# A change to a kernel

A Trainium2 kernel in raw Bass. Each change is traced through the code before it is run; then its result is given, and at the end why.

## The inputs

From the reference program:

~~~python
D_MODEL = 1024
BATCH = 1
SEQ = 256
DEPTH = 2
CONV_WIDTH = D_MODEL // 2
CONV_GROUPS = 8
CONV_KERNEL = 31
N_HEADS = 8
HEAD_DIM = 64
N_KV_HEADS = 2
GQA = N_HEADS // N_KV_HEADS
ATTN_WIDTH = N_HEADS * HEAD_DIM
KV_WIDTH = N_KV_HEADS * HEAD_DIM
MIX_WIDTH = CONV_WIDTH + ATTN_WIDTH
N_BRANCH = 3
IN_WIDTH = 2 * CONV_WIDTH + ATTN_WIDTH + 6 * KV_WIDTH + N_HEADS * N_BRANCH
CMP_BLOCK = 32
CMP_STRIDE = 16
CMP_HIDDEN = 256
SEL_BLOCK = 64
SEL_TOPK = 8
WINDOW = 512
Q_BLOCK = 128
FORCE_BONUS = 1e4
NEG_INF = -1e30
D_FF = 2816
N_EXPERTS = 8
TOP_K = 2
D_FF_EXPERT = 3584
N_DENSE = (DEPTH + 1) // 2
N_MOE = DEPTH // 2
EPS = 1e-6
kernel_name = "hymba_conformer_nsa_moe_block"
_drawn_inputs = setup_inputs
def setup_inputs(seed: int = 0) -> dict:
    key = jax.random.key(seed)
    ks = jax.random.split(key, 32)
    def nrm(k, shape, scale):
        return jax.random.normal(k, shape, jnp.float32) * scale
    L, Dh = DEPTH, HEAD_DIM
    return {
        "x": nrm(ks[0], (BATCH, SEQ, D_MODEL), 1.0),
        "attn_norm_g": 1.0 + nrm(ks[1], (L, D_MODEL), 0.02),
        "w_in": nrm(ks[2], (L, D_MODEL, IN_WIDTH), D_MODEL ** -0.5),
        "conv_dw_w": nrm(ks[3], (L, CONV_KERNEL, CONV_WIDTH), CONV_KERNEL ** -0.5),
        "conv_dw_b": nrm(ks[4], (L, CONV_WIDTH), 0.02),
        "conv_ln_g": 1.0 + nrm(ks[5], (L, CONV_WIDTH), 0.02),
        "conv_ln_b": nrm(ks[6], (L, CONV_WIDTH), 0.02),
        "q_norm_g": 1.0 + nrm(ks[7], (L, Dh), 0.02),
        "k_norm_g": 1.0 + nrm(ks[8], (L, N_BRANCH, Dh), 0.02),
        "cmp_pos_k": nrm(ks[9], (L, CMP_BLOCK, Dh), 0.1),
        "cmp_pos_v": nrm(ks[10], (L, CMP_BLOCK, Dh), 0.1),
        "cmp_k_w1": nrm(ks[11], (L, CMP_BLOCK * Dh, CMP_HIDDEN), (CMP_BLOCK * Dh) ** -0.5),
        "cmp_k_b1": nrm(ks[12], (L, CMP_HIDDEN), 0.02),
        "cmp_k_w2": nrm(ks[13], (L, CMP_HIDDEN, Dh), CMP_HIDDEN ** -0.5),
        "cmp_k_b2": nrm(ks[14], (L, Dh), 0.02),
        "cmp_v_w1": nrm(ks[15], (L, CMP_BLOCK * Dh, CMP_HIDDEN), (CMP_BLOCK * Dh) ** -0.5),
        "cmp_v_b1": nrm(ks[16], (L, CMP_HIDDEN), 0.02),
        "cmp_v_w2": nrm(ks[17], (L, CMP_HIDDEN, Dh), CMP_HIDDEN ** -0.5),
        "cmp_v_b2": nrm(ks[18], (L, Dh), 0.02),
        "w_out": nrm(ks[19], (L, MIX_WIDTH, D_MODEL), MIX_WIDTH ** -0.5),
        "ffn_norm_g": 1.0 + nrm(ks[20], (L, D_MODEL), 0.02),
        "dense_w1": nrm(ks[21], (N_DENSE, D_MODEL, D_FF), D_MODEL ** -0.5),
        "dense_w3": nrm(ks[22], (N_DENSE, D_MODEL, D_FF), D_MODEL ** -0.5),
        "dense_w2": nrm(ks[23], (N_DENSE, D_FF, D_MODEL), D_FF ** -0.5),
        "router_w": nrm(ks[24], (N_MOE, D_MODEL, N_EXPERTS), D_MODEL ** -0.5),
        "moe_w1": nrm(ks[25], (N_MOE, N_EXPERTS, D_MODEL, D_FF_EXPERT), D_MODEL ** -0.5),
        "moe_w3": nrm(ks[26], (N_MOE, N_EXPERTS, D_MODEL, D_FF_EXPERT), D_MODEL ** -0.5),
        "moe_w2": nrm(ks[27], (N_MOE, N_EXPERTS, D_FF_EXPERT, D_MODEL), D_FF_EXPERT ** -0.5),
    }
def setup_inputs(seed=0):
    import zlib
    import numpy as np
    out = dict(_drawn_inputs(seed))
    spreads = {}
    factors = {'q_norm_g': 2.689,
     'k_norm_g': 4.149,
     'cmp_pos_k': 3.113,
     'cmp_k_b1': 8.0,
     'cmp_k_b2': 6.557,
     'cmp_v_b1': 2.822,
     'cmp_v_b2': 3.737}
    for name, (base, spread) in spreads.items():
        noise = np.random.default_rng([zlib.crc32(name.encode()), seed]).standard_normal(out[name].shape)
        drawn = base * np.exp(spread * noise) if base else spread * noise
        out[name] = __import__('jax').numpy.asarray(drawn.astype(out[name].dtype))
    for name, factor in factors.items():
        out[name] = (out[name] * factor).astype(out[name].dtype)
    return out
~~~

## The kernel

This version passes the check below. Parts that the changes do not touch are left out, as marked.

~~~python
from contextlib import ExitStack
import concourse.bass as bass
from concourse import mybir
P = 128
BANK = 512
ALU = mybir.AluOpType
ACT = mybir.ActivationFunctionType
F32 = mybir.dt.float32
F32R = mybir.dt.float32r
I32 = mybir.dt.int32
AX_X = mybir.AxisListType.X
NEG = -1e30
EPS = 1e-6
def hymba_trunk(nc, x, w_in, cmp_k_w1, cmp_v_w1, w_out, dense_w1, dense_w3, dense_w2,
                moe_w1, moe_w3, moe_w2, small, rows, router, out):
    S, D = x.shape
    L = w_in.shape[0]
    CONV = w_out.shape[1] // 2
    HD, KV, G = 64, 2, 4
# ... lines 20 to 22 left out
    NCMP = (S - CMP_BLOCK) // CMP_STRIDE + 1
    CPAD = 32
    MC = CPAD + NCMP
    HID = cmp_k_w1.shape[2]
# ... lines 27 to 29 left out
    KD = D // P
    NH = D // BANK
# ... lines 32 to 37 left out
    FCH = FE // BANK
    FB = BANK // P
# ... lines 40 to 42 left out
    col, at = {}, 0
# ... lines 44 to 48 left out
    SLOTS, SLOT, PIECE, RAW, SPLIT = 4, 8 * BANK, 4 * BANK, 7, 3
    DG = 2 * P
    NDG = FD // DG
# ... lines 52 to 70 left out
    RING, EXTRA, RING_AGAIN = 16, 2, 14
    FIRST_PARTS = (4, 5, 6, 7, 8, 9, 10, 11, 12, 13, 16, 17, 18, 19, 0, 1, 2, 3, 14, 15)
    ONCE = 4
    SUBS = (4, 3)
    BLOCKS = len(SUBS)
    CHUNK = tuple(sum(SUBS[:c]) for c in range(BLOCKS))
    assert sum(SUBS) == FCH
    HALF, QUARTER = P // 2, P // 4
    SHARED = tuple(((2, n * QUARTER, QUARTER, 0), (n, HALF, QUARTER, QUARTER), (n, 0, QUARTER, HALF),
                    (n, QUARTER, QUARTER, HALF + QUARTER)) for n in range(2))
    MIXED = (((0, 0, P, 0),), ((1, 0, HALF, 0), (2, 0, HALF, HALF)))
    PAIRED = (((0, 0, HALF, 0), (1, 0, HALF, HALF)),)
    WHOLE = (((0, 0, P, 0),), ((0, P, P, 0),))
    RANKS = ((0, 2, 3), (1, 4, 5), (6, 7))
    LANES = (SHARED, MIXED, PAIRED)
    TURNS = len(LANES)
    EARLY = tuple([("e1", 0, k, 0) for k in range(6)] + [("e3", 0, k, 0) for k in range(4)]
# ... lines 88 to 103 stand in the diff
        order = list(dict.fromkeys(key[:4] for key in uses(lanes)))
        return list(early) + [key for key in order if key not in early]
    def last_uses(lanes):
        return {key[:4]: n + 1 for n, key in enumerate(uses(lanes))}
    FETCH = [fetches(lanes, EARLY if t == 0 else ()) for t, lanes in enumerate(LANES)]
    FETCH_AGAIN = fetches(WHOLE, ())
    PART = [{key: m for m, key in enumerate(order)} for order in FETCH]
    PART_AGAIN = {key: m for m, key in enumerate(FETCH_AGAIN)}
    def phases(lanes, scattering, gathering, at):
        order = []
# ... lines 114 to 123 left out
    SIDE, at = [], 1
    for t, lanes in enumerate(LANES):
# ... lines 126 to 130 left out
        at = [0]
# ... lines 132 to 136 left out
    STEPS = tally([FCH * len(lanes) for lanes in LANES], FCH * len(WHOLE))
    OWN, FOUR = tally([len(lanes) for lanes in LANES], len(WHOLE)), tally([4] * TURNS, 4)
    COPIED = tally([2 * len(lanes) for lanes in LANES], 2 * len(WHOLE))
    SUMS = tally([2 * BLOCKS * len(lanes) for lanes in LANES], 2 * BLOCKS * len(WHOLE))
# ... lines 141 to 144 left out
        for t, lanes in enumerate(LANES):
# ... lines 146 to 161 left out
    with ctx:
# ... lines 163 to 179 left out
        ident = sb("ident", [P, P])
        before = sb("before", [P, P])
# ... lines 182 to 267 left out
        cpT = sq_[:, 0:NT * BANK].rearrange("p (i n) -> p i n", i=NT)
        attention_phase.close()
        def sb_d(name, shape, dt=F32):
            return dense_phase.enter_context(nc.sbuf_tensor(name, shape, dt))
        hT_hi, hT_lo = sb_d("hT_hi", [P, KD, S], F32R), sb_d("hT_lo", [P, KD, S], F32R)
        dact_hi, dact_lo = sb_d("dact_hi", [P, 2, 2, S], F32R), sb_d("dact_lo", [P, 2, 2, S], F32R)
        dsg, dact = sb_d("dsg", [P, 2, 2 * S]), sb_d("dact", [P, 2, 2 * S])
        dense_phase.close()
# ... lines 276 to 282 stand in the diff
        sel = sb_e("sel", [P, NT, 2 * P])
        selT = sb_e("selT", [P, 2, S])
        slot_weight = sb_e("slot_weight", [P, 2])
        key, rank, room, extra = sb_e("key", [P, E]), sb_e("rank", [P, E]), sb_e("room", [P, E]), sb_e("extra", [P, E])
        above, perm = sb_e("above", [P, E, E]), sb_e("perm", [P, E, E])
        moved = sb_e("moved", [P, NT, E, E])
        order_f, order_i = sb_e("order_f", [P, E]), sb_e("order_i", [P, E], I32)
        iota_x = sb_e("iota_x", [P, QUARTER + HALF])
# ... lines 291 to 293 left out
        bank = [ctx.enter_context(nc.psum_tensor(f"bank{b}", [P, BANK], F32)) for b in range(8)]
# ... lines 295 to 298 left out
        part_arrived = [sem(f"part{s}_arrived") for s in range(RING + ONCE)]
# ... lines 300 to 329 left out
        w_hi_ready, w_lo_ready, w_used = sem("w_hi_ready"), sem("w_lo_ready"), sem("w_used")
# ... lines 331 to 339 left out
        sg_ready, act_ready = sem("sg_ready"), sem("act_ready")
        actT_psum, actT_ready = sem("actT_psum"), sem("actT_ready")
        sel_ready, own_psum, own_ready = sem("sel_ready"), sem("own_psum"), sem("own_ready")
        xs_psum, xs_ready = sem("xs_psum"), sem("xs_ready")
        down_psum, summed, back_psum, added = sem("down_psum"), sem("summed"), sem("back_psum"), sem("added")
# ... lines 345 to 372 left out
        def last_read(key):
# ... lines 374 to 376 left out
            return {"win": (glu_psum, CC * (l + 1)) if c < 2 else (z_psum, 6 * l + Z_COUNT[c - 2][1]),
                    "cmp": (hid_psum, l + 1),
                    "wout": (wo_psum, 2 * NT * l + NH * (NT - 1) + c + 1)}[kind]
        def wait_slot(eng, kind, l, c):
            n = slot_of[kind, l, c]
            eng.wait_ge(slot_arrived[n % SLOTS], 16 * turn_of[kind, l, c])
        def wait_raw(eng, t):
# ... lines 384 to 390 stand in the diff
                home, at = scratch, s - 2 * SLOTS
            else:
                home, at = ring_more, s - 2 * SLOTS - 2 * SPLIT
            return home[:, at * PIECE:(at + 1) * PIECE]
        def nth(j, counts, n):
            at, again = counts
            return at[j] + n if isinstance(j, int) else j * again + (at[TURNS] + n)
        def used(j, lanes, key):
            return nth(j, USES, BASE + uses(lanes).index(key) + 1)
        def step(lanes, c, n, sub=0):
            return CHUNK[c] * len(lanes) + n * SUBS[c] + sub
        def sums(lanes, c, n):
            return 2 * (c * len(lanes) + n)
        def banks(j, what):
            return SIDES[SIDE[j][what] if isinstance(j, int) else SIDE_AGAIN[what]]
        def gather_banks(j):
            return SIDES[SIDE[j - 1]["xs"] if isinstance(j, int) and j > 0 else 0]
# ... lines 408 to 416 stand in the diff
            return nth(j, STEPS, step(lanes, c, n, SUBS[c] - 1) + 1)
        def all_sums(j, lanes, c, n):
            return nth(j, SUMS, sums(lanes, c, n) + 2)
        def part_place(j, key):
            return PLACE[PARTS[0][j] + PART[j][key]][0] if isinstance(j, int) else PART_AGAIN[key] % RING_AGAIN
        def wait_part(eng, j, key):
            if isinstance(j, int):
# ... lines 424 to 428 left out
        def rows_of(tile):
            return slice(tile[3], tile[3] + tile[2])
# ... lines 431 to 440 left out
        GLU_BANK = (0, 6, 7, 5)
        Z_COUNT, Z_BANK = ((5, 6), (1, 2), (3, 4)), ((0, 5), (2, 1), (4, 3))
        MEAN_BANK, VAR_BANK, DEV_BANK = (0, 1), (4, 6), (3, 1)
        ZDUP_BANK, HID_BANK, KC_BANK, CS_BANK = (6, 7), 2, 6, 7
# ... lines 445 to 447 left out
        PT_BANK = ((0, 7), (4, 5), (4, 6), (5, 6), (5, 6), (0, 7))
# ... lines 449 to 455 left out
        def _(sp):
# ... lines 457 to 459 left out
            for key in stream:
                if key in slot_of:
                    n = slot_of[key]
                    parts, dst, arrived = (2 * (n % SLOTS), 2 * (n % SLOTS) + 1), slot(n), slot_arrived[n % SLOTS]
                else:
                    t = piece_of[key]
                    parts, dst, arrived = (place(t),), raw(t), piece_arrived[t % RAW]
# ... lines 467 to 469 left out
                src, k, m = source(*key)
                dst = dst[:, 0:k * m].rearrange("p (k n) -> p k n", k=k)
                if key in halved:
                    sp.dma_start(dst[:, :, 0:S], src[:, :, 0:S]).then_inc(glu_arrived[0], 16)
                    if key[2] == 1:
                        for c in range(2):
                            sp.dma_start(view("win", key[1], c)[:, :, S:BANK],
                                         source("win", key[1], c)[0][:, :, S:BANK]).then_inc(glu_arrived[1], 16)
                else:
                    sp.dma_start(dst, src).then_inc(arrived, 16)
# ... lines 480 to 488 stand in the diff
                else:
                    n = SUBS[c] * BANK
                    src = (w1 if kind == "e1" else w3)[:, at, CHUNK[c] * BANK:CHUNK[c] * BANK + n]
                    dst = part(s)[:, 0:n]
                sp.dma_start(dst, src).then_inc(part_arrived[s], 16)
            for t in range(TURNS):
                w = {}
                for m, (kind, c, half, who) in enumerate(FETCH[t], PARTS[0][t]):
                    s, _, after = PLACE[m]
                    if after is not None:
                        sp.wait_ge(w_used, BASE + after)
# ... lines 500 to 503 left out
                    elif s < RING + ONCE - 1:
                        sp.wait_ge(*last_read(("wout", L - 1, NH - 1)))
                    else:
                        sp.wait_ge(hT_psum, 8 * L)
                    if who not in w:
                        if RANKS[t][who] == 0:
                            w[who] = weights(0)
                        else:
# ... lines 512 to 518 stand in the diff
                freed = [last_uses(WHOLE)[key] for key in FETCH_AGAIN]
                sp.wait_ge(w_used, BASE + USES[0][TURNS])
                with sp.Fori(0, E) as j:
                    w = weights(j)
                    for m, (kind, c, half, _) in enumerate(FETCH_AGAIN):
                        if m >= RING_AGAIN:
                            sp.wait_ge(w_used, nth(j, USES, BASE + freed[m - RING_AGAIN]))
# ... lines 526 to 532 stand in the diff
                sp.wait_ge(added, FOUR[0][TURNS - 1] + q + 1)
                sp.dma_start(out[i * P:(i + 1) * P, n * BANK:(n + 1) * BANK],
                             x_sb[:, i, n * BANK:(n + 1) * BANK]).then_inc(stored, 16)
            sp.wait_ge(stored, 16 * NT * NH)
        @block.gpsimd
        def _(pl):
            nc.gpsimd.memset(ident[:], 0.0).then_inc(const_step, 1)
# ... lines 540 to 555 left out
            nc.gpsimd.memset(tie[:, 0:1], float(16 * S * E)).then_inc(tie_ready, 1)
# ... lines 557 to 574 left out
            for l in range(L):
# ... lines 576 to 580 left out
                def squares(h):
                    pl.wait_ge(centred_ready, 2 * l + h + 1)
                    part = slice(2 * h, 2 * h + 2)
# ... lines 584 to 630 left out
        def _(sc):
# ... lines 632 to 636 left out
            def square_sum(m, i, n):
# ... lines 638 to 641 left out
                part = slice(n * BANK, (n + 1) * BANK)
# ... lines 643 to 656 left out
            for l in range(L):
# ... lines 658 to 680 left out
                def doubled(i):
                    sc.wait_ge(z_ready, 6 * l + Z_COUNT[1][i])
                    src = z[:, i, KC0:KC0 + 4 * HD].rearrange("p (a d) -> p a d", a=4)
# ... lines 684 to 716 left out
                def evacuate_pT(n, kv):
                    i, b, h0, nh = units[n]
                    sc.wait_ge(pT_psum, kv_count(l, n, kv))
                    src = bank[PT_BANK[n][kv]][:]
# ... lines 721 to 733 left out
                def attention_high(i, h):
                    sc.wait_ge(hT_ready, 4 * (2 * l) + 2 * i + h + 1)
                    part = (slice(None), slice(4 * h, 4 * h + 4), slice(i * P, (i + 1) * P))
# ... lines 737 to 833 left out
                if l == 0:
                    for g in range(NDG + 1):
                        if g >= 1:
                            sc.wait_ge(dact_ready, g)
                            if g >= 3:
                                sc.wait_ge(w_used, piece_of["d2", 0, g - 3] + 1)
# ... lines 840 to 842 left out
                        if g < NDG:
                            sc.wait_ge(w_used, piece_of["d1", 0, g] + 1)
# ... lines 845 to 850 left out
            for q in range(4):
                i, h = divmod(q, 2)
                sc.wait_ge(hback_psum, q + 1)
                nc.scalar.copy(h_rows[:, i, h * BANK:(h + 1) * BANK], bank[HBACK_BANK[q]][:]).then_inc(h_ready, 1)
            sc.wait_ge(lse_ready, 1)
            nc.scalar.activation(rv[:, 3, :], rv[:, 2, :], ACT.Exp).then_inc(lexp_ready, 1)
            nc.scalar.activation(cstat[:, 1:2], ones[:, 0:1], ACT.Silu)
            def gathered(j, lanes, q):
# ... lines 859 to 875 stand in the diff
                nc.scalar.copy(selT[:, n, :], b[:, 0:S]).then_inc(own_ready, 1)
                nc.scalar.copy(slot_weight[:, n:n + 1], b[:, S:S + 1]).then_inc(own_ready, 1)
            def turn(j, lanes, following=None):
                for c in range(BLOCKS):
                    for n in range(len(lanes)):
                        silu(j, lanes, c, n)
                    if c == 0:
                        for n in range(len(lanes)):
                            own_slots(j, n)
# ... lines 885 to 892 stand in the diff
                turn(t, LANES[t], LANES[t + 1] if t + 1 < TURNS else None)
            sc.wait_ge(trips_ready, 1)
            more = sc.value_load(trips_i[0:1, 0:1], min_val=0, max_val=1)
            with sc.If(more > 0):
                with sc.Fori(0, E) as j:
                    nc.scalar.activation(cstat[:, 1:2], ones[:, 0:1], ACT.Silu)
                    for q in range(4):
                        gathered(j, WHOLE, q)
                    turn(j, WHOLE)
        @block.vector
        def _(dv):
# ... lines 904 to 913 left out
            def mean_square(m, i):
                dv.wait_ge(ss_ready, NH * (NT * m + i + 1))
# ... lines 916 to 920 left out
            def normalise(m):
# ... lines 922 to 926 left out
                if m > 0:
                    dv.wait_ge(w_used, BASE)
# ... lines 929 to 948 left out
            def add_to_x(b, i, n):
                part = x_sb[:, i, n * BANK:(n + 1) * BANK]
# ... lines 951 to 958 left out
            for l in range(L):
                if l == 0:
                    normalise(0)
                def glu(c):
                    dv.wait_ge(sig_ready, CC * l + c + 1)
                    V.tensor_tensor(u[:, c, PAD:], bank[GLU_BANK[c]][:, 0:S], sig[:, c % 2, :], ALU.mult).then_inc(u_ready, 1)
# ... lines 965 to 979 left out
                def attention_low(i, h):
                    part = (slice(None), slice(4 * h, 4 * h + 4), slice(i * P, (i + 1) * P))
# ... lines 982 to 984 left out
                def z_low(c, part):
                    dv.wait_ge(z_hi_ready, 4 * l + 2 * (1 - c) + part + 1)
                    V.tensor_tensor(z_lo[part], view("win", l, 2 + c)[:, 4 * part:4 * part + 4, :],
                                    z_hi[part].bitcast(F32), ALU.subtract).then_inc(z_lo_ready, 1)
                def glu_low(c):
                    for half in range(2):
                        dv.wait_ge(glu_hi_ready, 4 * l + 2 * (c - 1) + half + 1)
                        V.tensor_tensor(glu_lo[c][:, half], view("win", l, half)[:, :, c * P:(c + 1) * P],
                                        glu_hi[c][:, half].bitcast(F32), ALU.subtract).then_inc(glu_lo_ready, 1)
                def blocks(a):
                    dv.wait_ge(blk_clear, l + 1)
                    dv.wait_ge(zdup_psum, 2 * l + a + 1)
                    for kv in range(KV):
                        for q in range(2):
                            r = slice(q * HD, (q + 1) * HD)
                            src = bank[ZDUP_BANK[a]][r, kv * S:(kv + 1) * S].rearrange("p (c o e) -> p c o e", e=2, o=8)
                            for half in range(2):
                                dst = blkT[r, a, 8 * half:8 * half + 8, kv * CPAD:kv * CPAD + NCMP]
# ... lines 1003 to 1231 left out
                if l == 0:
                    for g in range(NDG + 1):
# ... lines 1234 to 1243 left out
                        if g < NDG:
                            dv.wait_ge(dsg_ready, g + 1)
                            dv.wait_ge(w_used, piece_of["d3", 0, g] + 1)
# ... lines 1247 to 1306 left out
            def select_again(j):
                dv.wait_ge(own_psum, nth(j, OWN, 0))
# ... lines 1309 to 1332 left out
            dv.wait_ge(trips_ready, 1)
            def gated(j, lanes, c, n):
                dv.wait_ge(w_used, up_done(j, lanes, "e3", c, n))
                for sub in range(SUBS[c]):
                    dv.wait_ge(sg_ready, nth(j, STEPS, step(lanes, c, n, sub) + 1))
# ... lines 1338 to 1348 stand in the diff
                        V.tensor_scalar(ye[:, n, cols], b[:], slot_weight[:, n:n + 1], None,
                                        ALU.mult).then_inc(summed, 1)
                    else:
# ... lines 1352 to 1360 stand in the diff
                if isinstance(j, int) and j > 0:
                    add_back(j - 1)
# ... lines 1363 to 1375 stand in the diff
                    select_again(j)
                    turn(j, WHOLE)
                    add_back(j)
        @block.tensor
        def _(pe):
# ... lines 1381 to 1398 left out
            for l in range(L):
# ... lines 1400 to 1407 left out
                def z_product(c, i):
# ... lines 1409 to 1411 left out
                    dst = bank[Z_BANK[c][i]][:, 0:w.shape[2]]
                    if c == 2:
                        product(dst, lambda k: hT[:, k, r], lambda k: w[:, k, :], range(KD)).then_inc(z_psum, 1)
                        return
                    for part in range(2):
                        pe.wait_ge(z_lo_ready, 4 * l + 2 * (1 - c) + part + 1)
# ... lines 1418 to 1423 left out
                def glu_product(c):
# ... lines 1425 to 1428 left out
                    if c in glu_hi:
                        for half in range(2):
                            pe.wait_ge(glu_lo_ready, 4 * l + 2 * (c - 1) + half + 1)
                            dst, hi, lo = bank[GLU_BANK[c]][:, half * S:(half + 1) * S], glu_hi[c][:, half], glu_lo[c][:, half]
# ... lines 1433 to 1451 left out
                def compress():
                    rows_of = [bank[HID_BANK][a * HD:(a + 1) * HD, 0:HID] for a in range(2)]
# ... lines 1454 to 1467 left out
                def compress_second():
                    pe.wait_ge(hidT_ready, l + 1)
                    for a in range(2):
                        dst = bank[KC_BANK][0:MC, a * HD:(a + 1) * HD]
                        for k in range(2):
                            w2 = par[:, l, col["w2"] + (2 * a + k) * HD:col["w2"] + (2 * a + k + 1) * HD]
# ... lines 1474 to 1715 left out
                if l == 1:
# ... lines 1717 to 1720 left out
                    route(1, range(4, KD)).then_inc(logit_psum, 1)
                    token_rows(1)
                if l == 0:
                    keep_busy(3, 20)
                    pe.wait_ge(hTs_ready, 3)
                    def up(kind, g):
# ... lines 1727 to 1731 left out
                        for f in range(2):
                            dst = bank[(4 if kind == "d1" else 6) + g % 2][:, f * S:(f + 1) * S]
# ... lines 1734 to 1740 left out
                        last.then_inc(w_used, 1)
                    def down(g):
                        t = piece_of["d2", 0, g]
                        pe.wait_ge(w_lo_ready, t + 1)
                        pe.wait_ge(dact_lo_ready, g + 1)
                        hi, lo = split_views(t, 2)
                        order = [(f, n, i) for f in range(2) for n in range(NH) for i in range(NT)]
                        if g == NDG - 1:
                            order.sort(key=lambda o: o[2])
                        for f, n, i in order:
                            first, end = g == 0 and f == 0, g == NDG - 1 and f == 1
                            c = slice(n * BANK, (n + 1) * BANK)
                            dst, r = bank[2 * n + i][:], slice(i * P, (i + 1) * P)
                            T.matmul(dst, dact_hi[:, g % 2, f, r], hi[:, f, c], start=first, stop=False)
                            T.matmul(dst, dact_hi[:, g % 2, f, r], lo[:, f, c], start=False, stop=False)
                            last = T.matmul(dst, dact_lo[:, g % 2, f, r], hi[:, f, c], start=False, stop=end)
                            if end and (n, i) == (NH - 1, 0):
                                last.then_inc(dense_done, 1)
                        last.then_inc(w_used, 1)
# ... lines 1760 to 1769 left out
            T.matmul(bank[POS_BANK][:, COUNT0:COUNT0 + E], ones[:], chosen[:, 1, :], start=False, stop=True)
            T.matmul(bank[POS_BANK][:, 0:NT * E], before[:], chosen.rearrange("p i e -> p (i e)"), start=True, stop=False)
            T.matmul(bank[POS_BANK][:, E:2 * E], ones[:], chosen[:, 0, :], start=False, stop=True).then_inc(pos_psum, 1)
            def gather(j, lanes, q):
                width = len(lanes) * P
# ... lines 1775 to 1781 stand in the diff
                w = {}
                for x in readers(lanes[n]):
                    if x not in [y for lane in lanes[:n] for y in readers(lane)]:
                        wait_part(pe, j, (kind, c, at, x))
                    w[x] = part(part_place(j, (kind, c, at, x)))
                return w
            def last_tiles(lane):
                return [max(t for t, tile in enumerate(lane) if tile[0] == x) for x in readers(lane)]
            def vacated(j, lanes, kind, c, n, scattering):
                single = len(lanes) == 1
                if kind == "e1" and c == 0 and n == 0:
                    if isinstance(j, int) and j > 0:
                        pe.wait_ge(summed, SUMS[0][j] - 2)
                elif kind == "e1" and c == 0:
                    if scattering:
                        pe.wait_ge(sg_ready, all_steps(j, lanes, 0, 0))
                elif kind == "e1" and single:
                    pe.wait_ge(act_ready, all_steps(j, lanes, c - 1, 0))
                elif kind == "e1":
                    pe.wait_ge(summed, all_sums(j, lanes, c - 1, n))
                elif single and c >= 1:
                    pe.wait_ge(summed, all_sums(j, lanes, c - 1, 0))
                elif scattering and not single and c == 0 and n == 0:
                    pe.wait_ge(added, nth(j, FOUR, 0))
# ... lines 1806 to 1814 stand in the diff
                                pe.wait_ge(xs_ready, nth(j, FOUR, kk // 2 + 1))
# ... lines 1816 to 1864 stand in the diff
                pe.wait_ge(trips_ready, 1)
                if len(lanes) == 1 and scattering:
                    pe.wait_ge(added, nth(j, FOUR, 0))
                elif len(lanes) > 1:
                    pe.wait_ge(act_ready, all_steps(j, lanes, 0, 0))
                for i in range(NT):
                    T.transpose(bank[b][:, i * P:(i + 1) * P], sel[:, i, n * P:(n + 1) * P], ident[:])
                for i in range(NT):
                    for tile in lanes[n]:
# ... lines 1874 to 1883 stand in the diff
                    last.then_inc(back_psum, 1)
# ... lines 1885 to 1895 stand in the diff
                            own_slots(j, lanes, n, columns, scattering)
                    if c == BLOCKS - 1 and following is not None:
                        pe.wait_ge(sel_ready, SELECTS[0][j + 2])
# ... lines 1899 to 1907 stand in the diff
            for q in range(4):
# ... lines 1909 to 1915 stand in the diff
                with pe.Fori(0, E) as j:
                    pe.wait_ge(sel_ready, nth(j, SELECTS, SELECTS[1]))
                    pe.wait_ge(added, nth(j, FOUR, 0))
                    for q in range(4):
                        gather(j, WHOLE, q)
                    turn(j, WHOLE, (j + E,))
                    scatter(j, WHOLE)
def kernel(**inputs):
# ... lines 1924 to 1928 left out
    B, S, D = a["x"].shape
    L, P = a["w_in"].shape[0], 128
    HD, KV, G = 64, 2, 4
    def cols(v):
# ... lines 1933 to 1949 left out
    half = wo.shape[1] // 2
# ... lines 1951 to 1966 left out
~~~

## The check

Each version is built for the chip and then run in the instruction-level simulator with its race detector on. The run must end, and the outputs must be finite and agree with the reference within bounds. A version can fail by a data race, a semaphore race, a deadlock, NaN or inf, wrong values, a read of memory that it has not written, or a refusal by the build. The simulator fills memory that was never written with NaN and refuses most reads of bytes that still belong to an earlier tile. The race detector takes semaphore waits and drains, with what follows from them, as order. Queue order serves between TensorE's matmuls and transposes, except in the row-tile case below; on another engine it does not order a compute instruction's write after an earlier compute instruction's read, whatever the distance. It also counts as data races, when nothing orders them, two engines on one PSUM bank and 32-partition quadrant, reads included; two matmuls from different row tiles of one tiling mode into one bank and quadrant; and two Pool instructions in which different Q7 cores both read or both write the same 16 partitions, the cores being counted from each operand's start partition. A wait on an engine's compute instruction covers its earlier compute instructions. Most reads of SBUF or PSUM bytes last written under another tensor's name are refused, padding included.

## Change 1, to the kernel above

~~~diff
--- before.py
+++ after.py
@@ -88,16 +88,26 @@
                   + [("e1", 0, 6, 0), ("e3", 0, 4, 0), ("e3", 0, 5, 0), ("e1", 0, 7, 0)])
     def readers(lane):
         return tuple(dict.fromkeys(tile[0] for tile in lane))
-    def pieces_of(kind, c):
-        return 2 * SUBS[c] if kind == "e2" else KD
-    def together(lanes, kind):
-        return ((0, 1),) if lanes is SHARED and kind != "e2" else tuple((n,) for n in range(len(lanes)))
+    def split_end(lanes, c):
+        return lanes is PAIRED and c == BLOCKS - 1
+    def pieces_of(lanes, kind, c):
+        return KD if kind != "e2" else 2 * SUBS[c] + split_end(lanes, c)
+    def products(lanes, c, at):
+        whole = 2 * SUBS[c] - 2 if split_end(lanes, c) else 2 * SUBS[c]
+        if at < whole:
+            return [(2 * at + k, h, k * D + h * BANK) for k in range(2) for h in range(NH)]
+        h, first, n = ((0, 0, 4), (1, 0, 2), (1, 2, 2))[at - whole]
+        return [(2 * whole + first + k, h, k * BANK) for k in range(n)]
+    def of_sub(lanes, c, sub):
+        return [at for at in range(pieces_of(lanes, "e2", c)) if products(lanes, c, at)[0][0] // FB == sub]
+    def together(lanes):
+        return ((0, 1),) if lanes is SHARED else tuple((n,) for n in range(len(lanes)))
     def uses(lanes):
         order = []
         for c in range(BLOCKS):
             for kind in ("e1", "e3", "e2"):
-                for group in together(lanes, kind):
-                    order.extend((kind, c, part, x, n) for part in range(pieces_of(kind, c)) for n in group
+                for group in together(lanes):
+                    order.extend((kind, c, part, x, n) for part in range(pieces_of(lanes, kind, c)) for n in group
                                  for x in readers(lanes[n]))
         return order
     def fetches(lanes, early):
@@ -276,7 +286,7 @@
         def sb_e(name, shape, dt=F32):
             return expert_phase.enter_context(nc.sbuf_tensor(name, shape, dt))
         h_rows = sb_e("h_rows", [P, NT, D])
-        actT = sb_e("actT", [P, 4 * BANK])
+        actT = sb_e("actT", [P, 2, 2 * BANK])
         act_more = sb_e("act_more", [P, 4 * BANK])
         ring_more = sb_e("ring_more", [P, EXTRA * PIECE])
         ye = sb_e("ye", [P, 2, D])
@@ -384,7 +394,7 @@
             eng.wait_ge(piece_arrived[t % RAW], 16 * (t // RAW + 1))
         def part(s):
             if s >= RING:
-                return (act_more[:], actT[:], ye[:].rearrange("p a d -> p (a d)"), act[0])[s - RING]
+                return (act_more[:], actT[:].rearrange("p a n -> p (a n)"), ye[:].rearrange("p a d -> p (a d)"), act[0])[s - RING]
             if s < 2 * SLOTS:
                 home, at = ring, s
             elif s < 2 * SLOTS + 2 * SPLIT:
@@ -408,9 +418,15 @@
         def scatter_banks(j):
             return SIDES[(SIDE[j + 1]["back"] if j + 1 < TURNS else SIDE_AFTER) if isinstance(j, int) else 1]
         def turn_bank(j, c, n, sub):
-            return banks(j, ("e2", c, n))[(sub + 2) % 4]
+            return banks(j, ("e2", c, n))[2 + sub % 2]
+        def turn_step(lanes, c, n, sub):
+            return CHUNK[c] * len(lanes) + sub * len(lanes) + n if len(together(lanes)) == 1 < len(lanes) else step(lanes, c, n, sub)
+        def turned_columns(n, f):
+            return actT[:, n, f % (2 * FB) * P:(f % (2 * FB) + 1) * P]
         def down_bank(j, c, n, h):
-            return banks(j, ("e2", c, n))[2 + h]
+            return banks(j, ("e2", c, n))[h]
+        def down_done(j, lanes, c, n, at):
+            return used(j, lanes, ("e2", c, at, readers(lanes[n])[-1], n))
         def up_done(j, lanes, kind, c, n):
             return used(j, lanes, (kind, c, KD - 1, readers(lanes[n])[-1], n))
         def all_steps(j, lanes, c, n):
@@ -480,9 +496,14 @@
             def weights(e):
                 return (moe_w1[e].rearrange("(k p) n -> p k n", p=P), moe_w3[e].rearrange("(k p) n -> p k n", p=P),
                         moe_w2[e])
-            def fetch(w, s, kind, c, at):
+            def fetch(w, s, lanes, kind, c, at):
                 w1, w3, w2 = w
-                if kind == "e2":
+                if kind == "e2" and split_end(lanes, c) and at >= 2 * SUBS[c] - 2:
+                    f = CHUNK[c] * FB + 2 * (2 * SUBS[c] - 2)
+                    h, k, n = ((0, 0, 4), (1, 0, 2), (1, 2, 2))[at - (2 * SUBS[c] - 2)]
+                    src = w2[f * P:(f + 4) * P, h * BANK:(h + 1) * BANK].rearrange("(p k) n -> p k n", k=4)[:, k:k + n, :]
+                    dst = part(s)[:, 0:n * BANK].rearrange("p (k n) -> p k n", k=n)
+                elif kind == "e2":
                     f = CHUNK[c] * FB + 2 * at
                     src = w2[f * P:(f + 2) * P, :].rearrange("(p k) n -> p k n", k=2)
                     dst = part(s).rearrange("p (k n) -> p k n", k=2)
@@ -512,7 +533,7 @@
                             sp.wait_ge(order_ready, 1)
                             r = RANKS[t][who]
                             w[who] = weights(sp.value_load(order_i[0:1, r:r + 1], min_val=0, max_val=E - 1))
-                    fetch(w[who], s, kind, c, half)
+                    fetch(w[who], s, LANES[t], kind, c, half)
             sp.wait_ge(trips_ready, 1)
             more = sp.value_load(trips_i[0:1, 0:1], min_val=0, max_val=1)
             with sp.If(more > 0):
@@ -526,7 +547,7 @@
                         else:
                             last = m + RING_AGAIN * (FILLED_AGAIN[m] - 1)
                             sp.wait_ge(w_used, nth(j, USES, BASE + freed[last] - USES[1]))
-                        fetch(w, m % RING_AGAIN, kind, c, half)
+                        fetch(w, m % RING_AGAIN, WHOLE, kind, c, half)
                 sp.wait_ge(added, FOUR[0][TURNS] + E * FOUR[1])
             for q in range(NT * NH):
                 n, i = divmod(q, NT)
@@ -859,17 +880,18 @@
                 sc.wait_ge(xs_psum, nth(j, FOUR, q + 1))
                 width = len(lanes) * P
                 nc.scalar.copy(xs[:, 2 * q:2 * q + 2, 0:width],
-                               bank[gather_banks(j)[q]][:].rearrange("p (k s) -> p k s", k=2)[:, :, 0:width]).then_inc(xs_ready, 1)
+                               bank[gather_banks(j)[(q + 2) % 4]][:].rearrange("p (k s) -> p k s", k=2)[:, :, 0:width]).then_inc(xs_ready, 1)
             def silu(j, lanes, c, n):
                 sc.wait_ge(w_used, up_done(j, lanes, "e1", c, n))
                 for sub in range(SUBS[c]):
                     nc.scalar.activation(act[n][:, sub * BANK:(sub + 1) * BANK], bank[banks(j, ("e1", c, n))[sub]][:],
                                          ACT.Silu).then_inc(sg_ready, 1)
-            def turned(j, lanes, c, n):
+            def turned(j, lanes, c, group):
                 for sub in range(SUBS[c]):
-                    sc.wait_ge(actT_psum, nth(j, STEPS, step(lanes, c, n, sub) + 1))
-                    nc.scalar.copy(actT[:, sub * BANK:(sub + 1) * BANK],
-                                   bank[turn_bank(j, c, n, sub)][:]).then_inc(actT_ready, 1)
+                    for n in group:
+                        sc.wait_ge(actT_psum, nth(j, STEPS, turn_step(lanes, c, n, sub) + 1))
+                        nc.scalar.copy(actT[:, n, sub % 2 * BANK:(sub % 2 + 1) * BANK],
+                                       bank[turn_bank(j, c, n, sub)][:]).then_inc(actT_ready, 1)
             def own_slots(j, n):
                 sc.wait_ge(own_psum, nth(j, OWN, n + 1))
                 b = bank[banks(j, ("e2", 0, 0))[n]]
@@ -885,8 +907,8 @@
                     if c == BLOCKS - 1 and following is not None:
                         for q in range(4):
                             gathered(j + 1, following, q)
-                    for n in range(len(lanes)):
-                        turned(j, lanes, c, n)
+                    for group in together(lanes):
+                        turned(j, lanes, c, group)
             for q in range(4):
                 gathered(0, LANES[0], q)
             for t in range(TURNS):
@@ -1338,11 +1360,12 @@
                     cols = slice(sub * BANK, (sub + 1) * BANK)
                     V.tensor_tensor(act[n][:, cols], act[n][:, cols], bank[banks(j, ("e3", c, n))[sub]][:],
                                     ALU.mult).then_inc(act_ready, 1)
-            def summing(j, lanes, c, n):
-                dv.wait_ge(w_used, used(j, lanes, ("e2", c, 2 * SUBS[c] - 1, readers(lanes[n])[-1], n)))
-                if c == 0:
-                    dv.wait_ge(own_ready, nth(j, COPIED, 2 * (n + 1)))
-                for h in range(NH):
+            def summing(j, lanes, c, n, halves=range(NH)):
+                for h in halves:
+                    last = [at for at in range(pieces_of(lanes, "e2", c)) if h in [o[1] for o in products(lanes, c, at)]][-1]
+                    dv.wait_ge(w_used, down_done(j, lanes, c, n, last))
+                    if c == 0:
+                        dv.wait_ge(own_ready, nth(j, COPIED, 2 * (n + 1)))
                     cols = slice(h * BANK, (h + 1) * BANK)
                     b = bank[down_bank(j, c, n, h)]
                     if c == 0:
@@ -1352,9 +1375,11 @@
                         dv.wait_ge(summed, nth(j, SUMS, sums(lanes, c - 1, n) + h + 1))
                         V.scalar_tensor_tensor(out=ye[:, n, cols], in0=b[:], scalar=slot_weight[:, n:n + 1],
                                                in1=ye[:, n, cols], op0=ALU.mult, op1=ALU.add).then_inc(summed, 1)
-            def add_back(j):
+            def add_back(j, halves=range(NH)):
                 for q, b in enumerate(scatter_banks(j)):
                     n, i = divmod(q, NT)
+                    if n not in halves:
+                        continue
                     dv.wait_ge(back_psum, nth(j, FOUR, q + 1))
                     add_to_x(b, i, n).then_inc(added, 1)
             def turn(j, lanes, following=None):
@@ -1363,13 +1388,17 @@
                 for c in range(BLOCKS):
                     for n in range(len(lanes)):
                         gated(j, lanes, c, n)
-                    for n in range(len(lanes)):
-                        summing(j, lanes, c, n)
+                    if split_end(lanes, c):
+                        for h in range(NH):
+                            summing(j, lanes, c, 0, (h,))
+                            add_back(j, (h,))
+                    else:
+                        for n in range(len(lanes)):
+                            summing(j, lanes, c, n)
                     if c == 0 and following is not None:
                         select(following)
             for t in range(TURNS):
                 turn(t, LANES[t], t + 1 if t + 1 < TURNS else None)
-            add_back(TURNS - 1)
             more = dv.value_load(trips_i[0:1, 0:1], min_val=0, max_val=1)
             with dv.If(more > 0):
                 with dv.Fori(0, E) as j:
@@ -1775,7 +1804,7 @@
                 for k in range(2):
                     kk = 2 * q + k
                     for i in range(NT):
-                        last = T.matmul(bank[gather_banks(j)[q]][:, k * S:k * S + width], h_rows[:, i, kk * P:(kk + 1) * P],
+                        last = T.matmul(bank[gather_banks(j)[(q + 2) % 4]][:, k * S:k * S + width], h_rows[:, i, kk * P:(kk + 1) * P],
                                         sel[:, i, 0:width], start=(i == 0), stop=(i == NT - 1))
                 last.then_inc(xs_psum, 1)
             def arrived(j, lanes, n, kind, c, at):
@@ -1806,9 +1835,10 @@
                 else:
                     pe.wait_ge(sg_ready, all_steps(j, lanes, c, n))
             def up(j, lanes, kind, c, group, scattering):
+                after_sums = kind == "e1" and len(lanes) > 1 and (c >= 1 or isinstance(j, int) and j > 0 and 0 in group)
                 for kk in range(KD):
                     for n in group:
-                        if kk == 0:
+                        if kk == 0 and not after_sums:
                             vacated(j, lanes, kind, c, n, scattering)
                         if kind == "e1" and c == 0:
                             if n == 0 and kk % 2 == 0:
@@ -1816,49 +1846,57 @@
                             elif n == 1 and kk == 0:
                                 pe.wait_ge(xs_ready, nth(j, FOUR, 4))
                         w = arrived(j, lanes, n, kind, c, kk)
-                        for sub in range(SUBS[c]):
+                        subs = [sub for sub in (2, 3, 0, 1) if sub < SUBS[c]]
+                        for sub in subs:
+                            if kk == 0 and sub == 0 and after_sums:
+                                vacated(j, lanes, kind, c, n, scattering)
                             dst = bank[banks(j, (kind, c, n))[sub]]
                             for t, tile in enumerate(lanes[n]):
                                 mm = T.matmul(dst[rows_of(tile), :], xs[:, kk, slots_of(n, tile)],
                                               w[tile[0]][:, sub * BANK:(sub + 1) * BANK],
                                               start=(kk == 0), stop=(kk == KD - 1))
-                                if sub == SUBS[c] - 1 and t in last_tiles(lanes[n]):
+                                if sub == subs[-1] and t in last_tiles(lanes[n]):
                                     mm.then_inc(w_used, 1)
-            def transposes(j, lanes, c, n, gathering):
-                if gathering and c == BLOCKS - 1:
-                    if n == 0:
+            def transposes(j, lanes, c, n, sub, gathering):
+                gathered = gathering and c == BLOCKS - 1
+                if gathered and n > 0 and sub < 2:
+                    pe.wait_ge(xs_ready, nth(j + 1, FOUR, sub + 1))
+                if sub == 0:
+                    if gathered and n == 0:
                         pe.wait_ge(act_ready, all_steps(j, lanes, c, len(lanes) - 1))
+                    elif len(lanes) > 1:
+                        pe.wait_ge(act_ready, all_steps(j, lanes, c, n))
                     else:
-                        pe.wait_ge(xs_ready, FOUR[0][j + 2])
-                elif len(lanes) > 1:
-                    pe.wait_ge(act_ready, all_steps(j, lanes, c, n))
-                else:
-                    pe.wait_ge(sg_ready, all_steps(j, lanes, c, n))
-                for sub in range(SUBS[c]):
-                    pe.wait_ge(act_ready, nth(j, STEPS, step(lanes, c, n, sub) + 1))
-                    if c == 0 and n == 0 and sub == 2:
+                        pe.wait_ge(sg_ready, all_steps(j, lanes, c, n))
+                pe.wait_ge(act_ready, nth(j, STEPS, step(lanes, c, n, sub) + 1))
+                for k in range(FB):
+                    if split_end(lanes, c) and sub == SUBS[c] - 1:
+                        cols = act[n][:, sub * BANK + k:(sub + 1) * BANK:FB]
+                    else:
+                        f = (sub * FB + k // 2 * 2) * P + k % 2
+                        cols = act[n][:, f:f + 2 * P - 1:2]
+                    last = T.transpose(bank[turn_bank(j, c, n, sub)][:, k * P:(k + 1) * P], cols, ident[:])
+                last.then_inc(actT_psum, 1)
+            def down(j, lanes, c, group, sub, gathering):
+                for n in group:
+                    pe.wait_ge(actT_ready, nth(j, STEPS, turn_step(lanes, c, n, sub) + 1))
+                    if c == 0 and n == 0 and sub == 0:
                         pe.wait_ge(own_ready, nth(j, COPIED, 2 * len(lanes)))
-                    for k in range(FB):
-                        f = (sub * FB + k // 2 * 2) * P + k % 2
-                        last = T.transpose(bank[turn_bank(j, c, n, sub)][:, k * P:(k + 1) * P],
-                                           act[n][:, f:f + 2 * P - 1:2], ident[:])
-                    last.then_inc(actT_psum, 1)
-            def down(j, lanes, c, n):
-                parts = 2 * SUBS[c]
-                for at in range(parts):
-                    if at % 2 == 0:
-                        sub = max(at // 2, 1)
-                        pe.wait_ge(actT_ready, nth(j, STEPS, step(lanes, c, n, sub) + 1))
-                    w = arrived(j, lanes, n, "e2", c, at)
-                    for k in range(2):
-                        f0 = (2 * at + k) * P
-                        start, end = at == 0 and k == 0, at == parts - 1 and k == 1
-                        for h in range(NH):
+                    if gathering and c == BLOCKS - 1 and n > 0 and sub == 0:
+                        pe.wait_ge(xs_ready, nth(j + 1, FOUR, 4))
+                for at in of_sub(lanes, c, sub):
+                    if split_end(lanes, c) and at == pieces_of(lanes, "e2", c) - 1:
+                        scatter(j, lanes, (0,))
+                    for n in group:
+                        w = arrived(j, lanes, n, "e2", c, at)
+                        work = products(lanes, c, at)
+                        for f, h, column in work:
                             for t, tile in enumerate(lanes[n]):
                                 mm = T.matmul(bank[down_bank(j, c, n, h)][rows_of(tile), :],
-                                              actT[:, f0 + tile[3]:f0 + tile[3] + tile[2]],
-                                              w[tile[0]][:, k * D + h * BANK:k * D + (h + 1) * BANK], start=start, stop=end)
-                                if k == 1 and h == NH - 1 and t in last_tiles(lanes[n]):
+                                              turned_columns(n, f)[:, rows_of(tile)],
+                                              w[tile[0]][:, column:column + BANK],
+                                              start=(f == 0), stop=(f == FB * SUBS[c] - 1))
+                                if (f, h) == work[-1][:2] and t in last_tiles(lanes[n]):
                                     mm.then_inc(w_used, 1)
             def own_slots(j, lanes, n, columns, scattering):
                 b = banks(j, ("e2", 0, 0))[n]
@@ -1874,10 +1912,13 @@
                         last = T.matmul(bank[b][rows_of(tile), S:S + 1], sel[:, i, slots_of(n, tile)],
                                         wgt_tab[:, i, bass.ds(columns[tile[0]], 1)], start=(i == 0), stop=(i == NT - 1))
                 last.then_inc(own_psum, 1)
-            def scatter(j, lanes):
-                pe.wait_ge(summed, nth(j, SUMS, 2 * BLOCKS * len(lanes)))
+            def scatter(j, lanes, halves=range(NH)):
                 for q, b in enumerate(scatter_banks(j)):
                     h, i = divmod(q, NT)
+                    if h not in halves:
+                        continue
+                    if i == 0:
+                        pe.wait_ge(summed, nth(j, SUMS, 2 * BLOCKS * len(lanes) - 1 + h))
                     for n in range(len(lanes)):
                         last = T.matmul(bank[b][:], selT[:, n, i * P:(i + 1) * P], ye[:, n, h * BANK:(h + 1) * BANK],
                                         start=(n == 0), stop=(n == len(lanes) - 1))
@@ -1885,11 +1926,11 @@
             def turn(j, lanes, columns, previous=None, following=None):
                 scattering = previous is not None
                 for c in range(BLOCKS):
-                    for group in together(lanes, "e1"):
+                    for group in together(lanes):
                         up(j, lanes, "e1", c, group, scattering)
                         if scattering and c == 0 and group == (0,):
                             scatter(j - 1, previous)
-                    for group in together(lanes, "e3"):
+                    for group in together(lanes):
                         up(j, lanes, "e3", c, group, scattering)
                     if c == 0:
                         for n in range(len(lanes)):
@@ -1899,9 +1940,13 @@
                         pe.wait_ge(act_ready, all_steps(j, lanes, c, 0))
                         for q in range(4):
                             gather(j + 1, following, q)
-                    for n in range(len(lanes)):
-                        transposes(j, lanes, c, n, following is not None)
-                        down(j, lanes, c, n)
+                    for group in together(lanes):
+                        for sub in range(SUBS[c]):
+                            for n in group:
+                                transposes(j, lanes, c, n, sub, following is not None)
+                            if sub > 0:
+                                down(j, lanes, c, group, sub - 1, following is not None)
+                        down(j, lanes, c, group, SUBS[c] - 1, following is not None)
             keep_busy(2, 3)
             pe.wait_ge(sel_ready, SELECTS[0][1])
             pe.wait_ge(h_ready, 4)
@@ -1909,7 +1954,7 @@
                 gather(0, LANES[0], q)
             for t in range(TURNS):
                 turn(t, LANES[t], RANKS[t], LANES[t - 1] if t > 0 else None, LANES[t + 1] if t + 1 < TURNS else None)
-            scatter(TURNS - 1, LANES[TURNS - 1])
+            scatter(TURNS - 1, LANES[TURNS - 1], (1,))
             pe.wait_ge(trips_ready, 1)
             more = pe.value_load(trips_i[0:1, 0:1], min_val=0, max_val=1)
             with pe.If(more > 0):
~~~

### Trace

1. The hunks, in diff order:
 - `split_end`, `pieces_of`, `products`, `of_sub`, `together`, `uses`: PAIRED's last e2 block becomes 7 pieces, and SHARED interleaves e2 over both lanes.
 - `actT` becomes [P, 2, 2*BANK], same bytes; `part(17)` flattens it.
 - `turn_bank` becomes banks 2, 3 of the side and `down_bank` banks 0, 1; `turn_step`, `turned_columns` and `down_done` are new.
 - `fetch`: new w2 source for the split pieces; callers pass lanes.
 - ScalarE: `gathered` reads bank (q+2)%4; `turned` goes by group.
 - VectorE: `summing` and `add_back` take halves; the final `add_back` moves into `turn`.
 - TensorE: `gather`, `up` (sub order 2,3,0,1 and a late wait), `transposes`, `down`, `scatter` (per-half wait on `summed`), `turn`.

2. Split pieces. PAIRED, c=1, SUBS 3: whole = 4. at 0..3 are ordinary; at 4 gives f 8..11 for h 0; at 5 gives f 8,9 for h 1; at 6 gives f 10,11 for h 1. `pieces_of` is 6+1 = 7. `of_sub(2)` is 4, 5, 6, since 8//4 and 10//4 are 2. The source starts at f = 16+8 = 24 and ends at row 28*128 = 3584, the end of w2. Piece at 4 fills 4*512 = 2048 = PIECE; the others fill 1024 and only columns 0..1023 are read. Weight row is 4p+k, and the transpose takes `sub * BANK + k:(sub + 1) * BANK:FB`, columns 4p+k. Values agree, and every read byte was written by that piece's DMA.

3. Does the two-deep `actT` get overwritten early? `turned_columns` maps f=8 to slot column 0, matching sub 2 at sub%2 = 0. TensorE order is transposes 0, 1, down 0, transposes 2, down 1, and so on. The ScalarE copy of sub 2 waits for `actT_psum` of transposes 2, and that wait covers down 0 issued before it. Transposes 2 writes turn bank 2 after down 0 waited `actT_ready` for sub 0. Both directions are ordered.

4. Do the counts match for interleaved SHARED? `turn_step` is CHUNK*2 + sub*2 + n; ScalarE iterates sub, then n, and TensorE does likewise. For c=1, sub 2, n 1 it is 8+4+1 = 13, so the wait is 14 = STEPS for 7 subs of 2 lanes. MIXED and WHOLE fall back to `step`. `w_used` order is at, n, reader in both `uses` and `down`, and the readers (2, 0) finish in tile order 0, 3. Counts agree.

5. Own-slot banks. `own_slots` writes banks 0 and 1 of the ("e2", 0, 0) side, now the down banks. `if c == 0 and n == 0 and sub == 0` waits `own_ready` for all copies before the first down matmul. Closed by that line.

6. Gather permutation. q 0, 1, 2, 3 go to banks 2, 3, 0, 1 on both engines. For n>0, transposes of sub 0 and 1 wait `xs_ready` 1 and 2, which free banks 2 and 3; `down` waits 4 before banks 0 and 1. Consistent.

7. Late wait in `up`. With `after_sums`, subs 2 (and 3) write banks 2 and 3 before `vacated`. Those were turn banks, whose copies TensorE already waited for through `actT_ready`; the `summing` reads lie in banks 0 and 1, touched only after `vacated`. For c=1 the order is 2, 0, 1, with the wait before 0. The `w_used` increment moved to `subs[-1]`. No conflict.

8. PAIRED's tail. `summing` for h 0 needs at 4, h 1 needs at 6. `scatter(j, lanes, (0,))` comes before at 6 and waits `summed` base + 2*2*1-1+0 = 3: increments are c0 h0, h1, then c1 h0 = 3. VectorE needs only at 4, already issued, so there is no cycle. Single-lane waits place e1 c1 on e3 c0's side (`act_ready`), e3 c1 on the e2 c0 side (`summed`), and e2 c1 on e1's side (`sg_ready`). If the final back side is e3's, it was freed by the `act_ready` waits; the lines computing `SIDE_AFTER` are left out.

9. The two-lane scatter. Old code waited for all 2*BLOCKS*len(lanes) sums before any bank. New code: `if i == 0: pe.wait_ge(summed, nth(j, SUMS, 2 * BLOCKS * len(lanes) - 1 + h))`. For SHARED, j=0, that is 7 for h 0 and 8 for h 1. Increments for c=1 are n0h0 = 5, n0h1 = 6, n1h0 = 7, n1h1 = 8. The `ye` operand for h 0 is complete at 7. The question is whether the destination banks are free.

10. Which side holds the scatter? In turn 0, c=1, the gather waits only lane 0's `act_ready`, so it sits on e3 lane 0's side X. Lane 1's e2 waits on `xs_ready`, so it is on X; lane 0's e2 waits for lane 1's `act_ready`, so it is on Y. In turn 1, e1 lane 0 waits `SUMS[0][1] - 2` = 6, lane 0's sums alone, so it is on Y. `scatter(0, SHARED)` is issued directly behind it, with no wait for its silu, so its banks can only be X.

11. Banks on X: lane 1's `down_bank` is X[0] for h 0 and X[1] for h 1. In `scatter`, q 0 is (h 0, i 0) into X[0], and q 1 is (h 0, i 1) into X[1]. The wait of 7 covers sum n1h0, which read X[0]. Sum n1h1 reads X[1] and is what brings `summed` to 8; no wait stands between q 0 and q 1. The wait of 8 comes only at q 2.

12. Does another wait close it? Between lane 1's down and q 1 TensorE waits on: `summed` 6, `xs_ready` (ScalarE copies issued before `turned`), part arrivals (the printed refill waits are on `w_used`, TensorE's own count), and `summed` 7. None follows from n1h1. In time the sum likely ends during e1's matmuls, but nothing states it. The Trainium skill's PSUM page says a TensorE write and a VectorE read on one bank and quadrant at once collide, and that guarding is by bank and quadrant. MIXED into PAIRED repeats it.

13. Weighing. Splits, counts, `actT` slots and PAIRED's tail hold on the printed lines. The fault is step 11: TensorE's write of X[1] against VectorE's last `summing` read, unordered by any printed semaphore on every schedule. The forecast is a data race, first met when turn 1 scatters turn 0. The remaining doubt is the omitted phase lines, whose sides were inferred from the waits.

Verdict before the run: it fails with a data race (chance of passing: 10 in 100).

### Result

The version failed with a data race.

~~~text
PsumBankConflict: PSUM bank conflict (core 0): PE WRITE(bank5) and the earlier DVE READ(bank5) both use PSUM bank 5, partitions 0-31, and nothing orders them: the earlier instruction is DVE instruction #644 and engine PE is only synchronized with DVE instructions through #643.
Prior Instruction I-4345 : DVE TensorScalarPtr wait:S[summed]>=4 out=[dt.float32@ye_set+1536:[[2048, 128], [1, 512]]] in=[dt.float32@bank5_set:[[512, 128], [1, 512]], dt.float32@slot_weight_set+1:[[2, 128], [1, 1]], dt.float32@ye_set+1536:[[2048, 128], [1, 512]]] op0=AluOpType.mult reverse0=False op1=AluOpType.add reverse1=False apply_transpose=False is_tensor_scalar_addr=False is_scalar_tensor_tensor=True is_tensor_tensor_scan=False negate_second_output=False  update:S[summed]++1
Current Instruction I-9133 :  PE Matmult out=[dt.float32@bank5_set:[[512, 128], [1, 512]]] in=[dt.float32@ye_set:[[2048, 128], [1, 512]], dt.float32@selT_set+128:[[512, 128], [1, 128]]] start_tensor_calc=True stop_tensor_calc=False tile_size=(128, 128) tile_position=(0, 0) 
~~~

## Trying a fix

Steps 11 and 12 found it. DVE #644, waiting `summed>=4` and touching `ye+1536`, is turn 0's lane 1, h 1 sum. The matmult from `selT_set+128` is q 1. Both use bank5; the wait of 7 reaches only #643. Two lanes need all eight sums; PAIRED must keep 3.

~~~diff
--- before.py
+++ after.py
@@ -1919,5 +1919,5 @@
                         continue
                     if i == 0:
-                        pe.wait_ge(summed, nth(j, SUMS, 2 * BLOCKS * len(lanes) - 1 + h))
+                        pe.wait_ge(summed, nth(j, SUMS, 2 * BLOCKS * len(lanes) - (1 - h if len(lanes) == 1 else 0)))
                     for n in range(len(lanes)):
                         last = T.matmul(bank[b][:], selT[:, n, i * P:(i + 1) * P], ye[:, n, h * BANK:(h + 1) * BANK],
~~~

SHARED, MIXED and WHOLE now wait for 8 before q 0, so the last `summing` read precedes every scatter write. Their downs are issued earlier, so no cycle arises. PAIRED still waits 3 for h 0 and 4 for h 1; a full wait there would deadlock before piece 6. The remaining risk is a hidden fault in PAIRED's tail, whose final side likely differs from its down banks but rests on omitted lines. Chance of passing: 80 in 100.

The patched version passed the check.

The run confirms that waiting for the eighth sum orders #644 before q 1, and it met no fault in PAIRED's tail; the patched version was not run on a chip. The patch cures the fault. With two lanes it also holds q 0 for that sum, though X[0] is free at 7, so the overlap of q 0 with the last sum is given up. PAIRED keeps its split waits.

## Why change 1 failed

The rule comes from the message and the PSUM page of the Trainium skill: two engines on one bank and quadrant must be ordered. Before the change, `scatter` waited for all the sums before its first write, which protected these lines. The page gives a hardware error and wrong data for a real overlap. On a chip nothing forbids that overlap here, although the e1 matmuls issued in between make it unlikely; not run.

The trace in hindsight. The forecast of a data race was right, and step 11 decided it. The message confirms step 13's "first met when turn 1 scatters turn 0", since a wait of 4 belongs to turn 0.

Step 10 inferred the sides because the phase lines are left out; the message settles X[1] for this turn. Step 8 left `SIDE_AFTER` open; the pass of the patched version, which keeps the single-lane waits of 3 and 4, shows no conflict there in the simulator. Step 12's "MIXED into PAIRED repeats it" has the same formula, 7 of 8 sums, but it also needs the same placing of sides, which the left-out phase lines decide, and no run showed it by itself. The patched line removes that case too.

To carry over. When a full wait is split by halves, check the banks each half overwrites as well as the operands it reads. Another engine's last read of a destination bank must be ordered before the first write there on the same quadrant, by this wait or by another, for each lane count.
